# A change to a kernel

A Trainium2 kernel in raw Bass. Each change is traced through the code before it is run; then its result is given, and at the end why.

## The inputs

From the reference program:

~~~python
D_MODEL = 1024
BATCH = 1
SEQ = 256
DEPTH = 2
HEAD_DIM = 64
NSA_HEADS = 6
NSA_KV_GROUPS = 2
NSA_REP = NSA_HEADS // NSA_KV_GROUPS
N_BRANCH = 3
CMP_LEN = 32
CMP_STRIDE = 16
CMP_HIDDEN = 2 * HEAD_DIM
SEL_BLOCK = 64
SEL_TOP_N = 16
WINDOW = 512
NSA_Q_BLOCK = 32
MLA_HEADS = 5
MLA_Q_RANK = 256
MLA_KV_RANK = 128
MLA_NOPE_DIM = 64
MLA_ROPE_DIM = 32
MLA_V_DIM = 64
ATTN_Q_BLOCK = 128
RET_HEADS = 5
RET_CHUNK = 128
ROPE_THETA = 500000.0
PARTIAL_ROPE_DIM = HEAD_DIM // 4
RET_THETA = 10000.0
D_FF = 4 * D_MODEL
NORM_EPS = 1e-6
NEG_INF = -1e30
FORCE_SCORE = 1e9
NSA_Q_W = NSA_HEADS * HEAD_DIM
NSA_KV_W = NSA_KV_GROUPS * HEAD_DIM
NSA_GATE_W = NSA_HEADS * N_BRANCH
MLA_OUT_W = MLA_HEADS * MLA_V_DIM
RET_W = RET_HEADS * HEAD_DIM
MIX_WIDTH = NSA_Q_W + MLA_OUT_W + RET_W
IN_SIZES = (NSA_Q_W, NSA_KV_W, NSA_KV_W, NSA_KV_W, NSA_KV_W, NSA_KV_W, NSA_KV_W, NSA_GATE_W,
            MLA_Q_RANK, MLA_KV_RANK, MLA_ROPE_DIM, RET_W, RET_W, RET_W, RET_W)
CONV_K = 3
def setup_inputs(seed=0):
    out = dict(first_inputs(seed))
    for name, value in second_inputs(seed + 1).items():
        if name != "x":
            out[name + "_2"] = value
    return out
def setup_inputs(seed=0):
    import zlib
    import numpy as np
    out = dict(_drawn_inputs(seed))
    spreads = {}
    factors = {'cmp_pos_k': 8.0,
     'mla_q_norm': 8.0,
     'mla_kv_norm': 8.0,
     'ret_gn_gain': 6.011,
     'pool_scale_2': 3.314,
     'q_norm_w_2': 8.0,
     'k_norm_w_2': 8.0}
    for name, (base, spread) in spreads.items():
        noise = np.random.default_rng([zlib.crc32(name.encode()), seed]).standard_normal(out[name].shape)
        drawn = base * np.exp(spread * noise) if base else spread * noise
        out[name] = __import__('jax').numpy.asarray(drawn.astype(out[name].dtype))
    for name, factor in factors.items():
        out[name] = (out[name] * factor).astype(out[name].dtype)
    return out
~~~

## The kernel

This version passes the check below. Parts that the changes do not touch are left out, as marked.

~~~python
import concourse.bass as bass
from concourse import mybir
from contextlib import ExitStack
import numpy as np
F32 = mybir.dt.float32
I32 = mybir.dt.int32
F32R = mybir.dt.float32r
ALU = mybir.AluOpType
ACT = mybir.ActivationFunctionType
AX = mybir.AxisListType
P = 128
D = 1024
S = 256
TT = S // P
KC = D // P
# ... lines 16 to 24 left out
F1 = D_FF1 // P
# ... lines 26 to 46 left out
def _up_tiles():
    out = []
    for j in range(F1 // 2):
# ... lines 50 to 80 left out
def last_user(tiles, t, half):
    kind, j = tiles[t]
    n = 2 * j + half if isinstance(j, int) else None
# ... lines 84 to 89 left out
    if kind in ("wout", "up", "gate", "mix"):
        return {"wout": "wo", "up": "up", "gate": "g", "mix": "A"}[kind] + str(n)
    if kind == "gu":
        return ("gt", "up")[half] + str(j)
    if kind == "down":
        k = F1 if tiles is TILES1 else F2
        m = 8 * n + 7
        return f"dn{m // k}" + (f".{m % k}" if m % k != k - 1 else "")
    return (kind, j)[half]
def split_units(tiles):
    return [(t, half, last_user(tiles, t, half)) for t, (kind, _) in enumerate(tiles) if kind not in WHOLE
            for half in range(2)]
# ... lines 102 to 106 left out
def down_steps(kf):
    out = []
    for n in range(KC):
        for k in range(kf):
            if (n * kf + k) % 8 == 7 and k < kf - 1:
# ... lines 112 to 131 left out
def order1():
# ... lines 133 to 145 left out
    out += [f"mt{c}" for c in range(KC)] + [f"wo{n}" for n in range(KC)] + ["ss2"]
    out += [f"up{n}" for n in range(F1)]
    return out + down_steps(F1)
# ... lines 149 to 157 left out
def order2():
# ... lines 159 to 171 left out
    out += [f"wo{n}" for n in range(KC)] + ["ss2"]
# ... lines 173 to 205 left out
N_CONST = _place(CONSTS, [("ident", 128), ("rotp", 128), ("rotm", 128), ("rotr", 128), ("half", 128), ("ones", 128),
# ... lines 207 to 214 left out
def constants():
# ... lines 216 to 219 left out
    def rotation(starts, half):
        m = np.zeros((P, P), np.float32)
        for s in starts:
            for i in range(half):
                m[s + half + i, s + i] = -1.0
                m[s + i, s + half + i] = 1.0
# ... lines 226 to 231 left out
    put("half", (i[:, None] // HD == i[None, :] // HD).astype(np.float32))
# ... lines 233 to 244 left out
    e16, e32, e64 = (np.arange(0, d, 2, dtype=np.float32) / np.float32(d) for d in (16, 32, 64))
    power = lambda base, e: np.power(base, e.astype(np.float64)).astype(np.float32)
    one = np.float32(1.0)
    for s in (0, 64):
        inv[s:s + 16, 0] = np.tile(one / power(5e5, e16), 2)
        inv[s:s + 64, 2] = np.tile(one / power(1e4, e64), 2)
        inv[s:s + 16, 3] = np.tile(power(5e5, -e16), 2)
    inv[64:96, 1] = np.tile(one / power(5e5, e32), 2)
    put("inv", inv)
    g = np.log(1.0 - 2.0 ** (-5.0 - np.arange(RET_HEADS)))
    diff = (np.arange(S)[None, :] - i[:, None])[:, None, :]
    put("decay", np.where(diff >= 0, np.exp(np.maximum(diff, 0) * g[None, :, None]), 0.0) * HD ** -0.5)
    win = np.array([[2, 8], [4, 16]])
    w = win[i // HD]
    put("invc", 1.0 / np.minimum(np.arange(S)[None, None, :] + 1, w[:, :, None]))
    return c
def trn_kernel(nc, consts, vec1, vec2, once, pos, xin, stream, out):
    ctx = ExitStack()
    with ctx:
        def sb(name, shape, dt=F32):
            return ctx.enter_context(nc.sbuf_tensor(name, shape, dt))
        def bank(name):
            return ctx.enter_context(nc.psum_tensor(name, [P, 512], F32))
        def sem(name):
            return ctx.enter_context(nc.semaphore(name))
        cst = sb("cst", [P, N_CONST])
        v1all = sb("v1all", [P, LAYERS, N_V1])
        v1 = sb("v1", [P, N_V1])
        v2all = sb("v2all", [P, LAYERS, N_V2])
        v2 = sb("v2", [P, N_V2])
        onc = sb("onc", [P, N_ONCE])
        trig = sb("trig", [P, 2, 4, S])
        ring = sb("ring", [P, RING, TILE])
        x = sb("x", [P, KC, S])
        wH = sb("wH", [P, SPLIT, UNIT], F32R)
        wL = sb("wL", [P, SPLIT, UNIT], F32R)
        h_at = nc.sbuf_base
        hH = sb("hH", [P, KC, S], F32R)
        hL = sb("hL", [P, KC, S], F32R)
        BIG = 24 * S
        WORK = F1 * S * 2 - BIG
        region_at = nc.sbuf_base
        region = sb("region", [P, F1 * S * 2])
# ... lines 288 to 293 stand in the diff
        ny = sb("ny", [P, 2, S])
        nt2 = sb("nt2", [P, 2, S])
        rstd2 = sb("rstd2", [P, 2, S])
        nt, rstd = nt2[:, 0, :], rstd2[:, 0, :]
        tcs = sb("tcs", [P, 2, S])
        tss = sb("tss", [P, 2, S])
        tc, ts = tcs[:, 0, :], tss[:, 0, :]
        tmp4 = [tcs[:, 0, :], tcs[:, 1, :], tss[:, 0, :], tss[:, 1, :]]
        sq_in = work[:, 0:KC * S].rearrange("p (c s) -> p c s", c=KC)
        sq_h = nc.alloc_sbuf_tensor_at("sq_h", [P, KC, S], F32, offset=h_at)
        cursor = [0]
        def piece(*shape):
            n = 1
            for s_ in shape:
                n *= s_
            a = work[:, cursor[0]:cursor[0] + n]
            cursor[0] += n
            assert cursor[0] <= WORK
            if len(shape) == 2:
                a = a.rearrange("p (a b) -> p a b", a=shape[0])
            elif len(shape) == 3:
                a = a.rearrange("p (a b c) -> p a b c", a=shape[0], b=shape[1])
            return a
        rope1 = piece(11, S)
        tokm = piece(TT, TM1)
        qm = piece(MLA_HEADS, S)
        km = piece(MLA_HEADS, S)
        vm = piece(TT, 320)
        hid = piece(2, 32)
        gel = piece(3, 64)
        kcT = piece(NP16)
        grep = piece(2, 96)
        vbd = piece(384)
        pc = piece(192)
# ... lines 328 to 344 left out
        y1H = rounded("y1H", BIG + 8192, 4)
        y1L = rounded("y1L", BIG + 9216, 4)
        y2H = rounded("y2H", BIG + 0, 4)
        y2L = rounded("y2L", BIG + 1024, 4)
        modall = sb("modall", [P, LAYERS, 48])
        mod = sb("mod", [P, 48])
        mods = sb("mods", [P, 3, KC])
        adac = sb("adac", [P, 48])
        cb2 = onc[:, KC:KC + D]
        sm = sb("sm", [P, 2, 384])
        pr = sb("pr", [P, 2, 384])
        prT = sb("prT", [P, 2, 384])
        latsq3 = pr[:, :, :].rearrange("p a b -> p (a b)").rearrange("p (c s) -> p c s", c=3)
        nmax = sb("nmax", [P, NH1, 2])
        psumv = sb("psumv", [P, NH1, 2])
        coef = sb("coef", [P, NH1, 2])
# ... lines 361 to 378 left out
        def V1(name, i=None):
            at, w = VEC1[name]
            return v1[:, at:at + w] if i is None else v1[:, at + i:at + i + 1]
        def V2(name, i=None):
            at, w = VEC2[name]
            return v2[:, at:at + w] if i is None else v2[:, at + i:at + i + 1]
# ... lines 385 to 390 left out
        x_ready = sem("x_ready")
# ... lines 392 to 490 left out
        def _(sp):
# ... lines 492 to 503 left out
            def rest(tiles, turns, units, lo_base, layer, first):
                for t in range(RING, len(tiles)):
                    wait_free(tiles, turns, units, lo_base, layer, t - RING)
                    load(t % RING, first + t)
            def ahead(tiles, turns, units, lo_base, layer, first):
                n = len(tiles)
                for t in range(n - RING, n):
                    wait_free(tiles, turns, units, lo_base, layer, t)
                    load(t % RING, first + n + t % RING)
# ... lines 513 to 519 left out
                rest(TILES2, A2, SU2, LO2, layer, layer * T2 + LAYERS * T1)
                ahead(TILES2, A2, SU2, LO2, layer, layer * T2 + LAYERS * T1)
            rest(TILES2, A2, SU2, LO2, LAYERS - 1, (LAYERS - 1) * T2 + LAYERS * T1)
            for c in range(0, KC, 2):
                sp.wait_ge(x_ready, X_FINAL + c + 2)
                sp.dma_start(out[:, c:c + 2, :], x[:, c:c + 2, :]).then_inc(stored, 16)
            sp.wait_ge(stored, 16 * KC // 2)
        @block.tensor
        def _(pe):
            for b in range(BANKS):
                pe.sem_inc(acc_drained[b], 1)
            pe.wait_ge(inputs_in, 16 * 5)
            state = {}
            def enter(turns, layer, tiles, visits_base, units, lo_base):
                state.update(turns=turns, layer=layer, next=0, tiles=tiles, visits=visits_base, units=units,
                             lo_base=lo_base, unit=0)
            def open_acc(name):
                tn = state["turns"]
                assert tn.turn[name] == state["next"], name
                state["next"] += 1
                pe.wait_ge(acc_drained[tn.bank(name)], tn.free(name, state["layer"]))
                return acc[tn.bank(name)]
            def tile(kind, j):
                t = state["tiles"].index((kind, j))
                slot = t % RING
                n = len([u for u in range(len(state["tiles"])) if u % RING == slot])
                pe.wait_ge(got[slot], state["layer"] * (16 * n) + 16 * (state["visits"][slot] + t // RING + 1))
                return ring[:, slot, :]
            def next_unit():
                u = state["unit"]
                state["unit"] += 1
                pe.wait_ge(lo_ready, state["layer"] * len(state["units"]) + (state["lo_base"] + u + 1))
                return wH[:, u % SPLIT, :], wL[:, u % SPLIT, :]
            def split_product(out, w, y, first, last):
# ... lines 554 to 559 stand in the diff
                wh, wl = blocks(next_unit())
                a = open_acc(name)
                for c in range(KC):
                    if h_base is not None:
# ... lines 564 to 570 stand in the diff
                for t in range(TT):
                    a = open_acc(f"{kind}{j}{t}")
                    for c in range(KC):
                        wh, wl = (v[:, c % 4, 0:n] for v in parts[c // 4])
                        hh, hl = hH[:, c, t * P:(t + 1) * P], hL[:, c, t * P:(t + 1) * P]
                        last = split_product(a[:, 0:n], (hh, hl), (wh, wl), c == 0, c == KC - 1)
                    last.then_inc(acc_full, 1)
                    if (kind, j, t) == ("tm", 0, 0):
                        rot1("r4")
            def down(kf, ready, base):
                wh = wl = None
                for n in range(KC):
                    a = open_acc(f"dn{n}")
                    for k in range(kf):
                        m = n * kf + k
                        if m % 8 == 0:
# ... lines 587 to 594 stand in the diff
            def sum_squares(name, base):
                sq = sq_in if name == "ss2" else sq_h
                a = open_acc(name)
                for c in range(KC):
                    if c % 2 == 0:
                        pe.wait_ge(sq_ready, base + c // 2 + 1)
                    last = pe.matmul(a[:, 0:S], C("ones"), sq[:, c, :], start=c == 0, stop=c == KC - 1)
                last.then_inc(acc_full, 1)
            def rotate(name, m, src, rows=slice(0, P)):
                a = open_acc("rot_" + name)
                pe.matmul(a[rows, 0:S], m, src, start=True, stop=True).then_inc(acc_full, 1)
            def drained(name):
                tn = state["turns"]
                pe.wait_ge(acc_drained[tn.bank(name)], tn.drained(name, state["layer"]))
            def attention(head, n, base, filler):
                L = state["layer"]
                for i in range(n + 2):
                    if i < n:
                        q, k, _ = head(i)
                        pe.wait_ge(s_drained, L * n + (base + i + 1))
                        b = ps_s[i % 2]
                        pe.matmul(b[:, 0:P], q[:, 0:P], k[:, 0:P], start=True, stop=True)
                        pe.matmul(b[:, P:3 * P], q[:, P:S], k, start=True, stop=True).then_inc(s_full, 1)
                    if 1 <= i <= n:
                        j = i - 1
                        pe.wait_ge(p_ready, L * n + (base + j + 1))
                        pe.wait_ge(pt_copied, L * n + (base + j + 1))
                        for c in range(3):
                            last = pe.transpose(ps_t[:, c * P:(c + 1) * P], pr[:, j % 2, c * P:(c + 1) * P], C("ident"))
                        last.then_inc(pt_full, 1)
                    if i >= 2:
                        j = i - 2
                        _, _, v = head(j)
                        pe.wait_ge(pt_copied, L * n + (base + j + 2))
# ... lines 629 to 637 left out
            hs = lambda c: (hH[:, c, :], hL[:, c, :])
            with pe.Fori(0, LAYERS) as L:
# ... lines 640 to 776 left out
                for n in range(KC):
                    project(f"wo{n}", hs)
                sum_squares("ss2", L * 8 + 4)
                for n in range(F1):
                    project(f"up{n}", hs, KC if n == 0 else None)
                down(F1, a_ready, 0)
            enter(AF, 0, TILES2, VISITS2, SU2, LO2)
            sum_squares("ssf", LAYERS * 8)
            with pe.Fori(0, LAYERS) as L:
                enter(A2, L, TILES2, VISITS2, SU2, LO2)
                sum_squares("ss1", L * 8 + Q2)
                for i, u in enumerate(STEPS2):
# ... lines 789 to 792 left out
                    if i in SQUARES_AT:
# ... lines 794 to 796 left out
                        pe.matmul(a[:, :], C("half"), sq2[:, 2 * b:2 * b + 2, :], start=True, stop=True).then_inc(acc_full, 1)
# ... lines 798 to 823 left out
                for n in range(KC):
                    wh, wl = blocks(next_unit())
                    for name, first, k in (("P", 0, 2), ("C", 2, 2), ("A", 4, 4)):
                        a = open_acc(f"{name}{n}")
                        for c in range(first, first + k):
                            yh, yl = (y1H, y1L) if c < 4 else (y2H, y2L)
                            last = split_product(a[:, 0:S], (wh[:, c, :], wl[:, c, :]), (yh[:, c % 4, :], yl[:, c % 4, :]),
                                                 c == first, c == first + k - 1)
                        last.then_inc(acc_full, 1)
                for n in range(KC):
                    project(f"wo{n}", hs, merged_base=0 if n == 0 else None)
# ... lines 835 to 842 left out
        def _(act):
# ... lines 844 to 853 left out
            act.activation(ada_t, cb2, ACT.Tanh, scale=0.5).then_inc(ctanh, 1)
            own = [0]
            def link(ins):
                own[0] += 1
                ins.then_inc(act_step, 1)
                act.wait_ge(act_step, own[0])
# ... lines 860 to 870 left out
            def round_h(count):
                for c in range(KC):
                    act.wait_ge(h_pre, count + (c + 1))
                    act.activation(hH[:, c, :], tmp4[c % 4], ACT.Copy).then_inc(hh_ready, 1)
            def out_and_norm(first_unit, x_count, tn, L):
                for n in range(KC):
                    feed(first_unit + n + 1 + SPLIT)
                    if n % 2 == 1:
                        act.wait_ge(x_ready, x_count + (n + 1))
# ... lines 880 to 884 left out
            def feed(count):
                tn, L = fed["tn"], fed["L"]
                for u in range(fed["next"], min(count, len(fed["units"]))):
                    t, half, _ = fed["units"][u]
                    slot = t % RING
                    if half == 0:
# ... lines 891 to 894 left out
                    act.activation(wH[:, u % SPLIT, :], ring[:, slot, half * UNIT:(half + 1) * UNIT], ACT.Copy)\
                        .then_inc(hi_ready, 1)
                    fed["next"] = u + 1
            def estimate(tn, name, L, i):
                act.wait_ge(acc_drained[tn.bank(name)], tn.drained(name, L))
                link(act.activation(ny[:, i, :], nv[:, i, :], ACT.Ln))
                act.activation(ny[:, i, :], ny[:, i, :], ACT.Exp, scale=-0.5).then_inc(y_ready, 1)
            def down_squares(steps, x_count):
                release = {name: u for u, (_, _, name) in enumerate(fed["units"]) if name.startswith("dn")}
                for name in steps:
                    if "." not in name and int(name[2:]) % 2 == 1:
                        n = int(name[2:])
                        act.wait_ge(x_ready, x_count + (n + 1))
# ... lines 908 to 922 left out
            with act.Fori(0, LAYERS) as L:
# ... lines 924 to 943 left out
                act.activation(gate, tokm[:, :, GT:GT + 18], ACT.Exp, scale=-1.0).then_inc(gexp, 1)
                def behind(i):
                    if i == 3:
                        act.wait_ge(ge, L * 2 + 1)
                        act.activation(gel[:, 1, 0:60], gel[:, 1, 0:60], ACT.Exp, scale=-2.0 * GELU_C).then_inc(ge, 1)
# ... lines 949 to 951 left out
                    if i == 8:
                        act.activation(rgx_(), tokm[:, :, RG:RG + 320], ACT.Tanh, scale=0.5).then_inc(gexp, 1)
# ... lines 954 to 969 left out
                    if i == 16:
                        act.wait_ge(gn_v, L + 1)
                        link(act.activation(gnst[:, 3, :], gnst[:, 2, :], ACT.Ln))
                        act.activation(gnst[:, 3, :], gnst[:, 3, :], ACT.Exp, scale=-0.5).then_inc(gn_y, 1)
                attention(NH1, 0, L, behind)
                feed(24 + SPLIT // 2)
                for c in range(KC):
                    a = full(A1, f"mt{c}", L)
                    act.activation(hH[:, c, :], a[:, 0:S], ACT.Copy).then_inc(tH_ready, 1)
# ... lines 979 to 981 left out
                for n in range(F1):
                    a = full(A1, f"up{n}", L)
                    if n >= 4:
                        act.wait_ge(a_ready, L * F1 + (n - 3))
# ... lines 986 to 988 left out
                    act.wait_ge(up_squared, L * F1 + (n + 1))
                    act.activation(aH[:, n, :], tmp4[n % 4], ACT.Copy).then_inc(aH_ready, 1)
                    feed(32 + n + 1 + SPLIT)
                down_squares(down_steps(F1), L * (2 * KC) + KC)
                end_layer()
            estimate(AF, "ssf", 0, 0)
            for i in range(4):
                act.wait_ge(x_ready, LAYERS * 2 * KC + 2 * i + 2)
                square_pair(i, sq_h)
            end_layer()
            with act.Fori(0, LAYERS) as L:
# ... lines 1000 to 1006 left out
                for i, u in enumerate(STEPS2):
# ... lines 1008 to 1020 left out
                    if i in SQUARES_AT:
# ... lines 1022 to 1024 left out
                        act.activation(ny[:], ny[:], ACT.Exp, scale=-0.5).then_inc(y_ready, 1)
                for b in range(2):
                    a = full(A2, f"pw{b}", L)
                    act.activation(y1H[:, b, :], a[:, 0:S], ACT.Identity, scale=V2("pscale", b)).then_inc(ypH_ready, 1)
# ... lines 1029 to 1031 left out
                def gates(i):
                    for n in gates_at(i):
                        take(A2, f"g{n}", L, big[:, n, :], func=ACT.Tanh, scale=0.5)
# ... lines 1035 to 1040 left out
                for n in range(KC):
                    feed(44 + n + 1 + SPLIT)
                    act.wait_ge(mg_ready, L * KC + (n + 1))
                    act.activation(hH[:, n, :], merged[:, n % 4, :], ACT.Copy).then_inc(mgH_ready, 1)
                out_and_norm(52, L * (2 * KC) + X2, A2, L)
                round_h(L * (2 * KC) + (H2 + KC))
                for n in range(F2):
# ... lines 1048 to 1050 left out
                    act.activation(r4[n % 4], a[:, 0:S], ACT.Tanh, scale=0.5).then_inc(tanh_ready, 1)
                    feed(60 + 2 * n + 1 + SPLIT)
                    act.wait_ge(aT_ready, L * F2 + (n + 1))
                    act.activation(aH[:, n, :], pair2[n % 2], ACT.Copy).then_inc(a2H_ready, 1)
# ... lines 1055 to 1058 left out
        def _(dve):
            own = [0]
            def link(ins):
                own[0] += 1
                ins.then_inc(dve_step, 1)
                dve.wait_ge(dve_step, own[0])
# ... lines 1065 to 1068 left out
            TTN, TSC, STT = nc.vector.tensor_tensor, nc.vector.tensor_scalar, nc.vector.scalar_tensor_tensor
# ... lines 1070 to 1082 left out
            link(TSC(k, k, magic, None, ALU.add))
            link(TSC(k, k, magic, None, ALU.subtract))
            link(STT(r, k, -c1, ang, ALU.mult, ALU.add))
            link(STT(r, k, -c2, r, ALU.mult, ALU.add))
            link(STT(r, k, -c3, r, ALU.mult, ALU.add))
            lim = 3.1415925
            TSC(trig[:, 1, :, :], r, lim, -lim, ALU.min, ALU.max).then_inc(trig_arg, 1)
            link(STT(k, r, -1.0, r, ALU.mult, ALU.max))
            TSC(trig[:, 0, :, :], k, -1.0, float(np.pi / 2), ALU.mult, ALU.add).then_inc(trig_arg, 1)
            dve.wait_ge(ctanh, 1)
            link(STT(cb2, ada_t, 1.0, cb2, ALU.add, ALU.mult))
# ... lines 1094 to 1098 left out
            def ada(j, half, L):
                slot = TILES1.index(("ada", j)) % RING
                n = len([u for u in range(T1) if u % RING == slot])
                if half == 0:
                    dve.wait_ge(got[slot], L * (16 * n) + 16 * (TILES1.index(("ada", j)) // RING + 1))
                products = ring[:, slot, half * UNIT:(half + 1) * UNIT]
                STT(products, products, 1.0, cb2, ALU.mult, ALU.mult, accum_out=adac[:, 2 * j + half:2 * j + half + 1])\
                    .then_inc(ada_dve, 1)
            fed = {}
            def feed_layer(tiles, units, lo_base, L):
                fed.update(tiles=tiles, units=units, lo_base=lo_base, L=L, next=0)
            def feed(count):
                for u in range(fed["next"], min(count, len(fed["units"]))):
                    t, half, _ = fed["units"][u]
                    dve.wait_ge(hi_ready, fed["L"] * len(fed["units"]) + (fed["lo_base"] + u + 1))
                    TTN(wL[:, u % SPLIT, :], ring[:, t % RING, half * UNIT:(half + 1) * UNIT],
                        wH[:, u % SPLIT, :].bitcast(F32), ALU.subtract).then_inc(lo_ready, 1)
                    fed["next"] = u + 1
                    kind, j = fed["tiles"][min(t + 1, len(fed["tiles"]) - 1)] if half else fed["tiles"][t - 1]
                    if kind == "ada":
                        ada(j, 1 - half, fed["L"])
            def rest_of(dst, src, hi):
                return TTN(dst, src, hi.bitcast(F32), ALU.subtract)
            def norm_out(gain, shift, count):
                for c in range(KC + 1):
                    if c < KC:
                        last = STT(tmp4[c % 4], x[:, c, :], gain(c), rstd, ALU.mult, ALU.mult)
                        if shift is not None:
                            link(last)
                            last = TSC(tmp4[c % 4], tmp4[c % 4], shift(c), None, ALU.add)
                        last.then_inc(h_pre, 1)
                    if c >= 1:
                        dve.wait_ge(hh_ready, count + c)
                        rest_of(hL[:, c - 1, :], tmp4[(c - 1) % 4], hH[:, c - 1, :]).then_inc(h_ready, 1)
            def last_product(steps, units, turns, L, evac):
                release = {name: u for u, (_, _, name) in enumerate(units) if name.startswith("dn")}
                for name in steps:
                    if "." not in name:
# ... lines 1137 to 1142 stand in the diff
            def refine(i, count, v=None, y=None, t=None, dst=None):
                v = nv[:, i, :] if v is None else v
                y = ny[:, i, :] if y is None else y
                t = nt if t is None else t
                dst = rstd if dst is None else dst
                link(TTN(t, y, y, ALU.mult))
                link(STT(t, v, -0.5, t, ALU.mult, ALU.mult))
                link(STT(dst, t, 1.5, y, ALU.add, ALU.mult))
            def rope(tn, name, L, src, tab, outs, signal, rows=slice(0, P)):
                turn_of_rope[0] ^= 1
                tc, ts = tcs[:, turn_of_rope[0], :], tss[:, turn_of_rope[0], :]
                TTN(tc[rows, :], src, trig[rows, 0, tab, :], ALU.mult)
                a = full(tn, "rot_" + name, L)
                TTN(ts[rows, :], a[rows, 0:S], trig[rows, 1, tab, :], ALU.mult)\
                    .then_inc(acc_drained[tn.bank("rot_" + name)], 1)
                dve.wait_ge(acc_drained[tn.bank("rot_" + name)], tn.drained("rot_" + name, L))
                for dst, part in outs:
                    last = TTN(dst, tc[part, :], ts[part, :], ALU.add)
                last.then_inc(signal, 1)
            def scores(i, n, base, L, scale):
                if i >= 2:
                    dve.wait_ge(p_ready, L * n + (base + i - 1))
                dve.wait_ge(s_full, L * n + (base + i + 1))
                STT(sm[:, i % 2, :], ps_s[i % 2][:, 0:384], scale, C("mask"), ALU.mult, ALU.add).then_inc(s_drained, 1)
                dve.wait_ge(s_drained, L * n + (base + i + 3))
                nc.vector.tensor_reduce(nmax[:, i, 0:1], sm[:, i % 2, 0:P], AX.X, ALU.max, negate=True)
                nc.vector.tensor_reduce(nmax[:, i, 1:2], sm[:, i % 2, P:3 * P], AX.X, ALU.max, negate=True)\
                    .then_inc(nmax_ready, 1)
            with dve.Fori(0, LAYERS) as L:
                own[0] = 0
                nc.vector.tensor_copy(v1[:], v1all[:, L, :]).then_inc(vec_ready, 1)
                dve.wait_ge(vec_ready, L + 1)
                feed_layer(TILES1, SU1, 0, L)
                mean_square(A1, "ss1", L, 0, D)
# ... lines 1177 to 1199 left out
                def shifted(src, j):
# ... lines 1201 to 1205 left out
                    for g in range(2):
                        part = fk[j][:, :, g, :]
# ... lines 1208 to 1210 left out
                        TTN(part[:, 0:8, :], a0, pos_[:, 0:8].unsqueeze(2).to_broadcast([P, 8, N_CMP]), ALU.add)
                        last = TTN(part[:, 8:16, :], a1, pos_[:, 8:16].unsqueeze(2).to_broadcast([P, 8, N_CMP]), ALU.add)
# ... lines 1213 to 1224 left out
                for c in range(2):
                    STT(cqn[:, c, :], raw[:, 7 + c, :], V1("qn", c), rstd, ALU.mult, ALU.mult).then_inc(lat_ready, 1)
                dve.wait_ge(y_ready, L * Y1 + 3)
                refine(1, None)
                STT(cqn[:, 2, :], raw[:, 9, :], V1("kvn", 0), rstd, ALU.mult, ALU.mult).then_inc(lat_ready, 1)
# ... lines 1230 to 1235 left out
                link(TSC(gate, gate, 1.0, None, ALU.add))
                nc.vector.reciprocal(gate, gate).then_inc(gate_ready, 1)
                dve.wait_ge(gate_ready, L + 1)
                def output(i):
# ... lines 1240 to 1242 left out
                    if kind != "mla":
                        b = 3 * hh + (1 if kind == "slc" else 2)
                        link(TTN(coef[:, i, :].unsqueeze(2), coef[:, i, :].unsqueeze(2), gate[:, :, b:b + 1], ALU.mult))
                    dve.wait_ge(o_full, L * NH1 + (i + 1))
                    for t in range(TT):
# ... lines 1248 to 1252 left out
                        else:
                            m = mixed[:, t, 64 * hh:64 * hh + 64]
                            last = STT(m, o, coef[:, i, t:t + 1], m, ALU.mult, ALU.add)
                    last.then_inc(o_drained, 1)
                def decay_scores(hh):
# ... lines 1258 to 1261 left out
                    TTN(w[:, 0:S], a[:, 0:S], decay[:, hh, :], ALU.mult)
                    TTN(w[:, S:S + P], a[:, S:S + P], decay[:, hh, 0:P], ALU.mult).then_inc(rw_ready, 1)
# ... lines 1264 to 1269 left out
                def gelu_argument():
# ... lines 1271 to 1273 left out
                    link(TTN(gu, gx, gx, ALU.mult))
                    link(TSC(gu, gu, 0.044715, 1.0, ALU.mult, ALU.add))
                    TTN(gu, gu, gx, ALU.mult).then_inc(ge, 1)
                def gelu():
                    gu, gd = gel[:, 1, 0:60], gel[:, 2, 0:60]
                    dve.wait_ge(ge, L * 2 + 2)
                    link(TSC(gd, gu, 1.0, None, ALU.add))
                    link(nc.vector.reciprocal(gu, gd))
                    link(nc.vector.memset(hid[:, :, :], 0.0))
                    for j in range(2):
                        last = TTN(hid[:, j, :].rearrange("p (g n) -> p g n", g=2)[:, :, 0:N_CMP],
# ... lines 1285 to 1302 left out
                def mask_values():
                    a = full(A1, "vbd", L)
                    TTN(vbd[0:96, :].rearrange("p (h d) -> p h d", h=NSA_HEADS),
# ... lines 1306 to 1311 left out
                def compressed_softmax():
                    split = lambda v: v.rearrange("p (t g n) -> p g t n", t=TT, g=2)
                    for g in range(2):
                        a = full(A1, f"cs{g}", L)
                        STT(split(pc)[:, g, :, :], a[:, 0:96].rearrange("p (t n) -> p t n", t=TT), HD ** -0.5,
                            split(C("cmask"))[:, g, :, :], ALU.mult, ALU.add).then_inc(acc_drained[A1.bank(f"cs{g}")], 1)
                        dve.wait_ge(acc_drained[A1.bank(f"cs{g}")], A1.drained(f"cs{g}", L))
                    link(nc.vector.tensor_reduce(cst12[:, 0, :], pc3, AX.X, ALU.max))
                    TTN(pc3, pc3, bc(cst12[:, 0, :]), ALU.subtract).then_inc(csub, 1)
                def compressed_weights():
                    dve.wait_ge(cexp, L + 1)
                    link(TTN(pc[:], pc[:], C("ckeep"), ALU.mult))
                    link(nc.vector.tensor_reduce(cst12[:, 1, :], pc3, AX.X, ALU.add))
# ... lines 1325 to 1327 left out
                    link(TTN(cst12[:, 2, :].rearrange("p (t h) -> p t h", t=TT),
                             cst12[:, 2, :].rearrange("p (t h) -> p t h", t=TT), g4[:, :, :, 0], ALU.mult))
                    TTN(pc3, pc3, bc(cst12[:, 2, :]), ALU.mult).then_inc(pc_ready, 1)
                def add_compressed():
                    dve.wait_ge(o_drained, L * NH1 + 11)
                    for t in range(TT):
                        a = full(A1, f"co{t}", L)
                        TTN(mixed[:, t, 0:384], a[:, 0:384], mixed[:, t, 0:384], ALU.add)\
# ... lines 1336 to 1357 left out
                def group_norm(i):
                    if i == 14:
                        dve.wait_ge(acc_drained[A1.bank(f"ro{RET_HEADS - 1}")], A1.drained(f"ro{RET_HEADS - 1}", L))
                        link(nc.vector.tensor_reduce(gnst[:, 0, :], o10, AX.X, ALU.add))
                        link(TSC(gnst[:, 1, :], gnst[:, 0, :], 1.0 / HD, None, ALU.mult))
                    if i == 14:
                        link(TTN(o10, o10, bg(gnst[:, 1, :]), ALU.subtract))
                        link(TTN(s10, o10, o10, ALU.mult))
                    if i == 15:
                        link(nc.vector.tensor_reduce(gnst[:, 4, :], s10, AX.X, ALU.add))
                        TSC(gnst[:, 2, :], gnst[:, 4, :], 1.0 / HD, EPS, ALU.mult, ALU.add).then_inc(gn_v, 1)
                    if i == 12:
                        dve.wait_ge(gexp, L * 2 + 2)
                        link(STT(gx_, gx_, 1.0, tokm[:, :, RG:RG + 320], ALU.add, ALU.mult))
                    if i == 13:
                        link(TTN(gx_, gx_, V1("gn").unsqueeze(1).to_broadcast([P, TT, 320]), ALU.mult))
                    if i == 17:
                        dve.wait_ge(gn_y, L + 1)
                        refine(0, None, gnst[:, 2, :], gnst[:, 3, :], gnst[:, 4, :], gnst[:, 5, :])
                        link(TTN(o10, o10, bg(gnst[:, 5, :]), ALU.mult))
                    if i == 17:
                        link(STT(mixed[:, :, 704:1024], ro_all(0).rearrange("p (t f) -> p t f", t=TT), 0.5, gx_,
                                 ALU.mult, ALU.mult))
                for i in range(NH1 + 2):
                    if i < NH1:
                        scores(i, NH1, 0, L, scale1(i))
                    if i >= 2:
                        output(i - 2)
                    others(i)
                    if i == NH1:
                        feed(24 + SPLIT // 2)
                dve.wait_ge(o_drained, L * NH1 + (NH1 + 1))
                dve.sem_inc(mixed_ready, 1)
                for c in range(KC):
                    dve.wait_ge(tH_ready, L * KC + (c + 1))
                    rest_of(hL[:, c, :], psum_of(A1, f"mt{c}")[:, 0:S], hH[:, c, :])\
                        .then_inc(acc_drained[A1.bank(f"mt{c}")], 1)
# ... lines 1395 to 1401 stand in the diff
                mean_square(A1, "ss2", L, 0, D)
                dve.wait_ge(y_ready, L * Y1 + 4)
                refine(0, None)
                norm_out(lambda c: V1("ln2", c), None, L * (2 * KC) + KC)
                for n in range(F1):
                    dve.wait_ge(aH_ready, L * F1 + (n + 1))
                    rest_of(aL[:, n, :], tmp4[n % 4], aH[:, n, :]).then_inc(a_ready, 1)
# ... lines 1409 to 1415 stand in the diff
                dve.wait_ge(ada_dve, L * (2 * N_ADA) + 2 * N_ADA)
                nc.vector.tensor_copy(modall[:, L, :], adac[:])
                end_layer()
            mean_square(AF, "ssf", 0, 0, D)
            dve.wait_ge(y_ready, YF + 1)
            refine(0, None)
            for c in range(KC):
                STT(x[:, c, :], x[:, c, :], onc[:, c:c + 1], rstd, ALU.mult, ALU.mult).then_inc(x_ready, 1)
            dve.wait_ge(x_ready, X2)
            end_layer()
            with dve.Fori(0, LAYERS) as L:
                own[0] = 0
                nc.vector.tensor_copy(v2[:], v2all[:, L, :]).then_inc(vec_ready, 1)
                dve.wait_ge(vec_ready, L + (LAYERS + 1))
                feed_layer(TILES2, SU2, LO2, L)
                nc.vector.memset(up_[:, :, 0:16], 0.0)
                nc.vector.memset(sw[:, :, 0:16], 0.0)
                nc.vector.memset(cv[:, :, 0:2], 0.0).then_inc(pad_ready, 1)
                link(STT(mod[:], modall[:, L, :], 0.5, V2("bada"), ALU.mult, ALU.add))
                link(STT(mods[:, 0, :], mod[:, 8:16], 1.0, V2("n1"), ALU.add, ALU.mult))
                link(STT(mods[:, 1, :], mod[:, 32:40], 1.0, V2("n2"), ALU.add, ALU.mult))
                link(TSC(mods[:, 2, :], mod[:, 16:24], 0.5, None, ALU.mult))
                mean_square(A2, "ss1", L, 0, D)
                feed(2)
                dve.wait_ge(y_ready, L * Y2N + (Y2 + 1))
                refine(0, None)
                norm_out(lambda c: mods[:, 0, c:c + 1], lambda c: mod[:, c:c + 1], L * (2 * KC) + H2)
                feed(SPLIT)
                pair = lambda v: v.unsqueeze(1).to_broadcast([P, 2, S])
                for i, u in enumerate(STEPS2):
                    if i in SQUARES_AT:
                        name = f"ssp{SQUARES_AT[i]}"
                        a = full(A2, name, L)
                        TSC(nv[:], a[:, :].rearrange("p (a s) -> p a s", s=S), 1.0 / HD, EPS, ALU.mult, ALU.add)\
                            .then_inc(acc_drained[A2.bank(name)], 1)
                    if i in REFINE_AT:
# ... lines 1452 to 1454 left out
                        STT(qk2[:, 2 * b:2 * b + 2, :], raw[:, 2 * b:2 * b + 2, :], V2("qn" if b < 2 else "kn", 0), rstd2[:],
                            ALU.mult, ALU.mult).then_inc(qn2_ready, 1)
                    if i in ROTATE_AT:
# ... lines 1458 to 1461 left out
                        TTN(tcs[:], qk2[:, 2 * b:2 * b + 2, :], pair(trig[:, 0, 3, :]), ALU.mult)
                        name = f"rotp{b}"
                        a = full(A2, name, L)
                        TTN(tss[:], a[:, :].rearrange("p (a s) -> p a s", s=S), pair(trig[:, 1, 3, :]), ALU.mult)\
                            .then_inc(acc_drained[A2.bank(name)], 1)
                        dve.wait_ge(acc_drained[A2.bank(name)], A2.drained(name, L))
                        TTN(qk2[:, 2 * b:2 * b + 2, :], tcs[:], tss[:], ALU.add).then_inc(qk2_ready, 1)
                    if u[:2] == "cc":
# ... lines 1470 to 1474 left out
                        TTN(cv[:, b, 2:2 + S], a[:, 0:S], cu[:, b, :], ALU.mult).then_inc(acc_drained[A2.bank(u)], 1)
                        dve.wait_ge(acc_drained[A2.bank(u)], A2.drained(u, L))
                        link(TSC(tc, cv[:, b, 2:2 + S], V2("conv", 4 + b), None, ALU.mult))
                        link(STT(tc, cv[:, b, 1:1 + S], V2("conv", 2 + b), tc, ALU.mult, ALU.add))
                        link(STT(tc, cv[:, b, 0:S], V2("conv", b), tc, ALU.mult, ALU.add))
                        TTN(yc[:, b, :], tc, cb[:, b, :], ALU.mult).then_inc(ycf_ready, 1)
                    feed(units_before(i + 1) + SPLIT)
                for b in range(2):
                    dve.wait_ge(ypH_ready, L * 2 + (b + 1))
                    STT(y1L[:, b, :], psum_of(A2, f"pw{b}")[:, 0:S], V2("pscale", b), y1H[:, b, :].bitcast(F32),
# ... lines 1485 to 1491 left out
                    dve.wait_ge(o_full, L * NH2 + (LAYERS * NH1 + i + 1))
                    for t in range(TT):
                        last = TSC(ya[:, t, 64 * i:64 * i + 64], ps_o[:, 64 * t:64 * t + 64], coef[:, i, t:t + 1], None, ALU.mult)
                    last.then_inc(o_drained, 1)
                def gates(i):
                    for n in gates_at(i):
                        feed(20 + n + 1 + SPLIT)
                for i in range(NH2 + 2):
                    if i < NH2:
                        scores(i, NH2, LAYERS * NH1, L, HD ** -0.5)
                    if i >= 1:
                        gates(i - 1)
                    if i >= 2:
                        output(i - 2)
                dve.wait_ge(o_drained, L * NH2 + (LAYERS * NH1 + NH2 + 1))
                dve.sem_inc(ya_ready, 1)
                gates(NH2 + 1)
                for c in range(4):
                    dve.wait_ge(tH_ready, L * 4 + (M2 + c + 1))
                    rest_of(y2L[:, c, :], psum_of(A2, f"yt{c}")[:, 0:S], y2H[:, c, :])\
                        .then_inc(acc_drained[A2.bank(f"yt{c}")], 1)
                for n in range(KC + 2):
                    if n < KC:
                        if n >= 2:
                            dve.wait_ge(mg_ready, L * KC + (n - 1))
                        if n >= 4:
                            dve.wait_ge(merged_ready, L * KC + (n - 3))
                        for m, name in enumerate(MIXERS):
                            a = full(A2, f"{name}{n}", L)
                            STT(product(n, m), big[:, KC * m + n, :], 1.0, a[:, 0:S], ALU.add, ALU.mult)\
                                .then_inc(acc_drained[A2.bank(f"{name}{n}")], 1)
                        feed(44 + n + 1 + SPLIT)
                    if n >= 2:
                        dve.wait_ge(mgH_ready, L * KC + (n - 1))
# ... lines 1526 to 1532 stand in the diff
                mean_square(A2, "ss2", L, 0, D)
                dve.wait_ge(y_ready, L * Y2N + (Y2 + 6))
                refine(0, None)
                norm_out(lambda c: mods[:, 1, c:c + 1], lambda c: mod[:, 24 + c:25 + c], L * (2 * KC) + (H2 + KC))
                for n in range(F2):
                    dve.wait_ge(tanh_ready, L * F2 + (n + 1))
                    g = psum_of(A2, f"gt{n}")
                    STT(tmp4[n % 4], r4[n % 4], 1.0, g[:, 0:S], ALU.add, ALU.mult)\
                        .then_inc(acc_drained[A2.bank(f"gt{n}")], 1)
                    feed(60 + 2 * n + 1 + SPLIT)
                    dve.wait_ge(acc_drained[A2.bank(f"gt{n}")], A2.drained(f"gt{n}", L))
                    u = full(A2, f"up{n}", L)
                    STT(pair2[n % 2], tmp4[n % 4], 0.5, u[:, 0:S], ALU.mult, ALU.mult).then_inc(aT_ready, 1)
                    dve.wait_ge(aT_ready, L * F2 + (n + 1))
                    dve.sem_inc(acc_drained[A2.bank(f"up{n}")], 1)
                    feed(60 + 2 * n + 2 + SPLIT)
                    dve.wait_ge(a2H_ready, L * F2 + (n + 1))
# ... lines 1550 to 1556 stand in the diff
                end_layer()
        @block.gpsimd
        def _(pool):
            own = [0]
            def link(ins):
                own[0] += 1
                ins.then_inc(pool_step, 1)
                pool.wait_ge(pool_step, own[0])
            TTN = nc.gpsimd.tensor_tensor
            with pool.Fori(0, LAYERS) as L:
                own[0] = 0
                pool.wait_ge(pad_ready, L + 1)
                w0 = 16
                for b, u in enumerate(("pa", "pb")):
                    pool.wait_ge(acc_drained[A2.bank(u)], A2.drained(u, L))
                    for j in range(2 if b == 0 else 4):
                        src, dst = (up_[:, b, :] if j == 0 else sw[:, (j - 1) % 2 * 2 + 1, :]), sw[:, j % 2 * 2 + 1, :]
                        link(TTN(dst[:, w0:w0 + S], src[:, w0:w0 + S], src[:, w0 - 2 ** j:w0 - 2 ** j + S], ALU.add))
                    lo, hi = sw[:, 1, :], sw[:, 3, :]
                    res = sw[:, 2 * b, w0:w0 + S]
                    TTN(res[0:64, :], lo[0:64, w0:w0 + S], invc[0:64, b, :], ALU.mult)
                    link(TTN(res[64:128, :], hi[64:128, w0:w0 + S], invc[64:128, b, :], ALU.mult))
                    link(TTN(res, res, up_[:, b, w0:w0 + S], ALU.subtract))
                    pool.sem_inc(pooled, 1)
                for n in range(KC):
                    name = f"{MIXERS[-1]}{n}"
                    pool.wait_ge(acc_drained[A2.bank(name)], A2.drained(name, L))
                    mg = product(n, 0)
                    link(TTN(mg, mg, product(n, 1), ALU.add))
                    TTN(mg, mg, product(n, 2), ALU.add).then_inc(mg_ready, 1)
                pool.sem_clear(pool_step)
def _blocks(w):
    k, n = w.shape
    b = np.zeros((P, k // P, P), np.float32)
# ... lines 1591 to 1708 left out
~~~

## The check

Each version is built for the chip and then run in the instruction-level simulator with its race detector on. The run must end, and the outputs must be finite and agree with the reference within bounds. A version can fail by a data race, a semaphore race, a deadlock, NaN or inf, wrong values, a read of memory that it has not written, or a refusal by the build. The simulator fills memory that was never written with NaN and refuses most reads of bytes that still belong to an earlier tile.

## Change 1, to the kernel above

~~~diff
--- before.py
+++ after.py
@@ -288,6 +288,8 @@
         def rounded(name, at, k):
             return nc.alloc_sbuf_tensor_at(name, [P, k, S], F32R, offset=region_at + 4 * at)
         aH, aL = rounded("aH", 0, F1), rounded("aL", F1 * S, F1)
+        aHL = nc.alloc_sbuf_tensor_at("aHL", [P, 2, F1, S], F32R, offset=region_at)
+        hHL = nc.alloc_sbuf_tensor_at("hHL", [P, 2, KC, S], F32R, offset=h_at)
         big = region[:, 0:BIG].rearrange("p (c s) -> p c s", s=S)
         work = region[:, BIG:BIG + WORK]
         nv = sb("nv", [P, 2, S])
@@ -554,6 +556,9 @@
                 pe.matmul(out, w[0], y[0], start=first, stop=False)
                 pe.matmul(out, w[0], y[1], start=False, stop=False)
                 return pe.matmul(out, w[1], y[0], start=False, stop=last)
+            def wide_product(out, w, both, first, last):
+                pe.matmul(out[:, :], w[0], both, start=first, stop=False)
+                return pe.matmul(out[:, 0:S], w[1], both[:, 0, :], start=False, stop=last)
             def blocks(parts):
                 return [v.rearrange("p (c n) -> p c n", n=P) for v in parts]
             def project(name, y, h_base=None, merged_base=None):
@@ -564,7 +569,11 @@
                         pe.wait_ge(h_ready, state["layer"] * (2 * KC) + (h_base + c + 1))
                     if merged_base is not None:
                         pe.wait_ge(merged_ready, state["layer"] * KC + (merged_base + c + 1))
-                    last = split_product(a[:, 0:S], (wh[:, c, :], wl[:, c, :]), y(c), c == 0, c == KC - 1)
+                    w = (wh[:, c, :], wl[:, c, :])
+                    if name[:2] == "wo":
+                        last = wide_product(a, w, hHL[:, :, c, :], c == 0, c == KC - 1)
+                    else:
+                        last = split_product(a[:, 0:S], w, y(c), c == 0, c == KC - 1)
                 last.then_inc(acc_full, 1)
             def project_tokens(kind, j, n):
                 parts = [[v.rearrange("p (c n) -> p c n", n=256) for v in next_unit()] for _ in range(2)]
@@ -587,8 +596,7 @@
                             wh, wl = blocks(next_unit())
                         if n == 0:
                             pe.wait_ge(ready, state["layer"] * kf + (base + k + 1))
-                        last = split_product(a[:, 0:S], (wh[:, m % 8, :], wl[:, m % 8, :]), (aH[:, k, :], aL[:, k, :]),
-                                             k == 0, k == kf - 1)
+                        last = wide_product(a, (wh[:, m % 8, :], wl[:, m % 8, :]), aHL[:, :, k, :], k == 0, k == kf - 1)
                         if m % 8 == 7 and k < kf - 1:
                             last.then_inc(acc_full, 1)
                     last.then_inc(acc_full, 1)
@@ -1137,6 +1145,16 @@
                         evac(int(name[2:]))
                     if name in release:
                         feed(release[name] + 1 + SPLIT)
+            def add_halves(a, scale, n):
+                for part in range(2):
+                    half = a[:, part * S:(part + 1) * S]
+                    if scale is None:
+                        last = TTN(x[:, n, :], half, x[:, n, :], ALU.add)
+                    else:
+                        last = STT(x[:, n, :], half, scale, x[:, n, :], ALU.mult, ALU.add)
+                    if part == 0:
+                        link(last)
+                return last
             def mean_square(tn, name, L, i, n):
                 a = full(tn, name, L)
                 TSC(nv[:, i, :], a[:, 0:S], 1.0 / n, EPS, ALU.mult, ALU.add).then_inc(acc_drained[tn.bank(name)], 1)
@@ -1395,7 +1413,7 @@
                 feed(24 + SPLIT)
                 for n in range(KC):
                     a = full(A1, f"wo{n}", L)
-                    TTN(x[:, n, :], a[:, 0:S], x[:, n, :], ALU.add).then_inc(x_ready, 1)
+                    add_halves(a, None, n).then_inc(x_ready, 1)
                     dve.wait_ge(x_ready, L * (2 * KC) + (n + 1))
                     dve.sem_inc(acc_drained[A1.bank(f"wo{n}")], 1)
                     feed(24 + n + 1 + SPLIT)
@@ -1409,7 +1427,7 @@
                     feed(32 + n + 1 + SPLIT)
                 def evac(n):
                     a = full(A1, f"dn{n}", L)
-                    TTN(x[:, n, :], a[:, 0:S], x[:, n, :], ALU.add).then_inc(x_ready, 1)
+                    add_halves(a, None, n).then_inc(x_ready, 1)
                     dve.wait_ge(x_ready, L * (2 * KC) + (KC + n + 1))
                     dve.sem_inc(acc_drained[A1.bank(f"dn{n}")], 1)
                 last_product(down_steps(F1), SU1, A1, L, evac)
@@ -1526,7 +1544,7 @@
                         rest_of(hL[:, n - 2, :], merged[:, (n - 2) % 4, :], hH[:, n - 2, :]).then_inc(merged_ready, 1)
                 for n in range(KC):
                     a = full(A2, f"wo{n}", L)
-                    STT(x[:, n, :], a[:, 0:S], mods[:, 2, n:n + 1], x[:, n, :], ALU.mult, ALU.add).then_inc(x_ready, 1)
+                    add_halves(a, mods[:, 2, n:n + 1], n).then_inc(x_ready, 1)
                     dve.wait_ge(x_ready, L * (2 * KC) + (X2 + n + 1))
                     dve.sem_inc(acc_drained[A2.bank(f"wo{n}")], 1)
                     feed(52 + n + 1 + SPLIT)
@@ -1550,7 +1568,7 @@
                     rest_of(aL[:, n, :], pair2[n % 2], aH[:, n, :]).then_inc(a2_ready, 1)
                 def evac(n):
                     a = full(A2, f"dn{n}", L)
-                    STT(x[:, n, :], a[:, 0:S], mod[:, 40 + n:41 + n], x[:, n, :], ALU.mult, ALU.add).then_inc(x_ready, 1)
+                    add_halves(a, mod[:, 40 + n:41 + n], n).then_inc(x_ready, 1)
                     dve.wait_ge(x_ready, L * (2 * KC) + (X2 + KC + n + 1))
                     dve.sem_inc(acc_drained[A2.bank(f"dn{n}")], 1)
                 last_product(down_steps(F2), SU2, A2, L, evac)
~~~

### Trace

1. The hunks in order.
- Hunk 1 adds two aliases: `aHL` [P, 2, F1, S] at `region_at`, over `aH` and `aL`, and `hHL` [P, 2, KC, S] at `h_at`, over `hH` and `hL`. Both are F32R.
- Hunk 2 adds `wide_product`: one matmul into `out[:, :]` (512 columns) and one into `out[:, 0:S]`.
- Hunk 3: `project` uses it for the names `wo*`, reading `hHL[:, :, c, :]`.
- Hunk 4: `down` uses it for every `dn*`, reading `aHL[:, :, k, :]`.
- Hunk 5 adds `add_halves` on DVE: two adds into `x[:, n, :]`, joined by `link` on `dve_step`.
- Hunks 6 to 9: the four evacuations of `wo{n}` and `dn{n}` call `add_halves`; `x_ready` and `acc_drained` keep their counts.

2. Do the aliases cover the right bytes? `h_at = nc.sbuf_base` is taken just before `hH`. `hH` holds 8 × 256 × 4 = 8192 bytes per partition and `hL` follows it, so `hHL[:, 0]` is `hH` and `hHL[:, 1]` starts at byte 8192, where `hL` starts if `sb` adds no gap; 8192 is a round size. D_FF = 4096 gives F1 = 32 (its constant, `D_FF1`, is in left-out lines). `aH` is at `region_at`, `aL` at `region_at + 4 * F1 * S`, 32768 bytes on, and `aHL[:, 1]` starts at 32 × 256 elements, the same byte. In the second stack `down(F2, ...)` indexes `aH[:, k]` and `aL[:, k]` with the same F1-sized layout, so `aHL[:, :, k, :]` names the same pair for k < F2. No new space is taken.

3. Who writes those bytes, and under which name? ACT writes `hH[:, c, :]` (`act.activation(hH[:, c, :], a[:, 0:S], ACT.Copy)`, and the `merged` copy), DVE writes `hL` through `rest_of`, and `aH`, `aL` likewise. Nothing writes under the names `hHL` or `aHL`. Is the read then one of bytes that belong to another tile? The kernel has a two-name precedent in `aH`, placed by `alloc_sbuf_tensor_at` over `region`, but there every read of `aH` follows a write of `aH`. `sq_h` over `hH` is the same: `square_pair(i, sq_h)` writes it and `sum_squares` reads it under that name. The `y1H` family is written as `y1H` and read as `y1H`. Even `big` and `work` are views of `region` itself, written and read as `region`. So every overlay that the printed lines show is written under its own name before it is read, and `hHL` and `aHL` are the first to be read only.

4. First such read. In layer L = 0 of the first stack, after the `mt{c}` transposes: `project("wo0", hs)`, c = 0, runs `pe.matmul(out[:, :], w[0], hHL[:, :, 0, :], start=True, ...)`. Its bytes 0..1023 were last written as `hH[:, 0, :]` by the ACT copy behind `tH_ready`, and bytes 8192..9215 as `hL[:, 0, :]` by `rest_of(hL[:, c, :], psum_of(A1, f"mt{c}")...)`. The last writers are the tensors `hH` and `hL`. The simulator refuses most reads of bytes that still belong to an earlier tile, and `hHL` has never written them. This read happens on every schedule. The values there are right; the owner is not.

5. Operand legality, which comes earlier, at the build. The moving operand is [128, 2, 256] with an outer step of 2048 elements for `hHL` and 8192 for `aHL`. The Trainium skill, "SBUF — State Buffer", says later dims are element steps along the partition and that a step of 32768 overflows the 16-bit field; 8192 fits, and both steps stay inside the tensor's row (4096 and 16384 elements). The output is 512 fp32 columns, exactly one bank of `bank(name)` [P, 512]. The form of a flat output against a three-dim moving operand appears in `pe.matmul(a[:, :], C("half"), sq2[:, 2 * b:2 * b + 2, :], ...)`; that one is fp32 and contiguous, so the stride here is new, but the element count, 512 on each side, matches.

6. Accumulation. For `wo0`, c = 0: the wide matmul has `start=True`, which clears the bank's bits and writes all 512 columns; the second adds `wl·hH` onto columns 0..255. For c = 1..7 both accumulate. Columns 0..255 end as Σ(wh·hH + wl·hH), columns 256..511 as Σ wh·hL: together the three terms of `split_product`. `stop=True` falls only on the narrow matmul; the Trainium skill, "PSUM — Partial Sum Buffer", says the last flag changes nothing on the chip, and that matmuls complete in program order, so `last.then_inc(acc_full, 1)` also covers the wide one. In `down`, the mid-group increment at `m % 8 == 7` still hangs on the later matmul.

7. Waits on the inputs. In `down`, `pe.wait_ge(ready, ... base + k + 1)` for n = 0 waits on `a_ready`, raised by `rest_of(aL[:, n, :] ...)`, which itself follows `dve.wait_ge(aH_ready, ...)`; both halves for k = 0, 15, 31 are complete. In the second stack `merged_ready` at c + 1 follows `rest_of(hL...)` behind `mgH_ready`. The wait before `wo0` of the first stack is in left-out lines; the bytes read are unchanged.

8. The wider bank. Columns 256..511 of a `wo` or `dn` bank are now written. `open_acc` waits on `acc_drained` of the whole bank, and the release `dve.sem_inc(acc_drained[...], 1)` comes after `dve.wait_ge(x_ready, ...)`, which the second half raises; the first half is complete by `link`. No other engine reads those banks in between.

9. `add_halves` on DVE. Part 0 writes `x[:, n, :]`, `link` raises `dve_step` and waits for `own[0]`, part 1 reads `x` back: the same-engine read after write is ordered. Each instruction has one PSUM tensor input; `scale` is a pointer scalar in SBUF. With a scale, x + s·h0 + s·h1 equals x + s·(h0 + h1). Does the extra count on `dve_step` break the loop? `own[0] = 0` opens each `Fori` body and each `link` pairs one increment with one wait, 16 more per layer; `end_layer` is in left-out lines, and the sixteen new links sit before it. `x_ready` still rises once per n: 1..8 for `wo`, 9..16 for `dn` at L = 0.

10. Weighing. Arithmetic, bank use and semaphores close in steps 6 to 9, and step 5 finds no rule that the build would enforce against the operands. What stays open is steps 3 and 4: `hHL` and `aHL` are separate tensors, read by the PE and never written under their names. The first meeting is the wide matmul of `wo0` in layer 0, on every schedule. If the simulator tracked only whether an address was ever written, the version would pass, since the data are correct. The forecast is a refused read of bytes still held by `hH` and `hL`.

Verdict before the run: it reads memory that it has not written, or goes out of bounds (chance of passing: 36 in 100).

### Result

The version read memory that it had not written, or went out of bounds.

~~~text
RuntimeError: Attempt to read data for sbuf tensor hHL_52 (id: 23) accessed memory that's potentially conflicting with
  - hH (line 265, 
~~~

## Trying a fix

Steps 3 and 4 found this: `hHL_52` (id 23) is the alias being read, and `hH`, credited to line 265, is the conflicting tensor; the message is cut there. Each pair needs one owning tensor, written and read through views. `aHL` has the same slip.

~~~diff
--- before.py
+++ after.py
@@ -280,6 +280,6 @@
         wL = sb("wL", [P, SPLIT, UNIT], F32R)
         h_at = nc.sbuf_base
-        hH = sb("hH", [P, KC, S], F32R)
-        hL = sb("hL", [P, KC, S], F32R)
+        hHL = sb("hHL", [P, 2, KC, S], F32R)
+        hH, hL = hHL[:, 0, :, :], hHL[:, 1, :, :]
         BIG = 24 * S
         WORK = F1 * S * 2 - BIG
@@ -288,7 +288,6 @@
         def rounded(name, at, k):
             return nc.alloc_sbuf_tensor_at(name, [P, k, S], F32R, offset=region_at + 4 * at)
-        aH, aL = rounded("aH", 0, F1), rounded("aL", F1 * S, F1)
         aHL = nc.alloc_sbuf_tensor_at("aHL", [P, 2, F1, S], F32R, offset=region_at)
-        hHL = nc.alloc_sbuf_tensor_at("hHL", [P, 2, KC, S], F32R, offset=h_at)
+        aH, aL = aHL[:, 0, :, :], aHL[:, 1, :, :]
         big = region[:, 0:BIG].rearrange("p (c s) -> p c s", s=S)
         work = region[:, BIG:BIG + WORK]
~~~

Writes to `hH`, `hL`, `aH` and `aL` now belong to the tensors that the wide matmuls read, at the same bytes and with the same space total. `sq_h` still starts at `h_at`. The risk is a left-out use that needs a tensor rather than a view, or a later complaint about the wide accumulation, whose upper columns never see `stop=True`. Neither looks likely, so a pass is expected. Chance of passing: 82 in 100.

The patched version passed the check.

The run confirms that one owner for each pair satisfies the check, and that the wide accumulation gives right values there; the patched version was not run on a chip. With `hL` directly after `hH`, the same instructions touch the same bytes under the same waits, so the patch only quiets the check and gives up no part of the change. The `aHL` hunk, tested only together with the other, is not proven necessary.

## Why change 1 failed

The rule is the simulator's: it refuses most reads of bytes that still belong to another tensor, these matmuls' reads among them. In the passing kernel the PE read `hH` and `hL` under the names that wrote them, and that protected these lines. Slices of one tensor keep the writer and the wide reader under one owner.

With `hL` at byte 8192, as the back-to-back allocation implies, the bytes and waits are those of the patched version, so only the checker objects; a chip run was not made.

The trace in hindsight. Steps 3 and 4 decided it. The result settles the doubt of step 10: the simulator tracks the owning tensor, not only whether an address was ever written. The failing run reached the simulator, so the build accepts the strided moving operand of step 5, and the pass of the patched version supports steps 6 to 9 in the simulator. Step 2 rested on left-out lines for F1 = 32 and on no gap between `hH` and `hL`, which the patched version no longer assumes. Step 3 rested on left-out lines for `square_pair`, step 5 for the dtype and layout of `sq2`, step 7 for the wait before `wo0` and step 9 for `end_layer`.

To carry over. When a change adds a tensor with `alloc_sbuf_tensor_at` over existing tensors and reads their bytes through it, check that those bytes were last written under the new name; the simulator refuses most such reads otherwise, whereas slices of one tensor share an owner.
